# A change to a kernel

A Trainium2 kernel in Tile for eight cores. Each change is traced through the code before it is run; then its result is given, and at the end why.

## The inputs

From the reference program:

~~~python
D_MODEL = 1024
BATCH = 1
SEQ = 512
DEPTH = 1
N_MIXERS = 2
EPS = 1e-6
POOL_WINDOWS = (2, 4, 8, 16)
POOL_GROUPS = 4
POOL_GC = D_MODEL // POOL_GROUPS
MLSTM_HEADS = 8
MLSTM_DV = D_MODEL // MLSTM_HEADS
MLSTM_DQK = MLSTM_DV // 2
QK_W = MLSTM_HEADS * MLSTM_DQK
V_W = MLSTM_HEADS * MLSTM_DV
IN_W = 2 * QK_W + 2 * V_W + 2 * MLSTM_HEADS
CONV_K = 4
CHUNK = 64
N_GROUPS = 4
EXPERTS_PER_GROUP = 4
N_EXPERTS = N_GROUPS * EXPERTS_PER_GROUP
TOP_K = 2
D_FF_EXPERT = D_MODEL // 2
N_POOL = (DEPTH + N_MIXERS - 1) // N_MIXERS
N_MLSTM = DEPTH // N_MIXERS
kernel_name = "hybrid_pool_mlstm_hmoe"
_drawn_inputs = setup_float32
def setup_float32(seed: int = 0) -> dict:
    key = jax.random.key(0)
    ks = jax.random.split(key, 20)
    D = D_MODEL
    f32 = jnp.float32
    nrm = lambda k, shape, s: jax.random.normal(k, shape, f32) * s
    b_f = (jnp.tile(jnp.linspace(3.0, 6.0, MLSTM_HEADS, dtype=f32)[None], (N_MLSTM, 1))
           + nrm(ks[8], (N_MLSTM, MLSTM_HEADS), 0.1))
    return {
        "x": nrm(ks[0], (BATCH, SEQ, D), 1.0),
        "mix_norm": 1.0 + nrm(ks[1], (DEPTH, D), 0.02),
        "pool_w": nrm(ks[2], (N_POOL, POOL_GROUPS, POOL_GC, POOL_GC), POOL_GC ** -0.5),
        "pool_scale": 1.0 + nrm(ks[3], (N_POOL, D), 0.02),
        "w_in": nrm(ks[4], (N_MLSTM, D, IN_W), D ** -0.5),
        "conv_w": nrm(ks[5], (N_MLSTM, CONV_K, 2 * QK_W), CONV_K ** -0.5),
        "conv_b": nrm(ks[6], (N_MLSTM, 2 * QK_W), 0.01),
        "gate_bias_i": nrm(ks[7], (N_MLSTM, MLSTM_HEADS), 0.01),
        "gate_bias_f": b_f,
        "head_norm": 1.0 + nrm(ks[9], (N_MLSTM, V_W), 0.02),
        "w_out": nrm(ks[10], (N_MLSTM, V_W, D), V_W ** -0.5),
        "ffn_norm": 1.0 + nrm(ks[11], (DEPTH, D), 0.02),
        "w_group_router": nrm(ks[12], (DEPTH, D, N_GROUPS), D ** -0.5),
        "b_group_router": nrm(ks[13], (DEPTH, N_GROUPS), 0.01),
        "w_expert_router": nrm(ks[14], (DEPTH, D, N_EXPERTS), D ** -0.5),
        "b_expert_router": nrm(ks[15], (DEPTH, N_EXPERTS), 0.01),
        "w_gate": nrm(ks[16], (DEPTH, N_EXPERTS, D, D_FF_EXPERT), D ** -0.5),
        "w_up": nrm(ks[17], (DEPTH, N_EXPERTS, D, D_FF_EXPERT), D ** -0.5),
        "w_down": nrm(ks[18], (DEPTH, N_EXPERTS, D_FF_EXPERT, D), D_FF_EXPERT ** -0.5),
        "final_norm": 1.0 + nrm(ks[19], (D,), 0.02),
    }
def setup_float32(seed=0):
    import zlib
    import numpy as np
    out = dict(_drawn_inputs(seed))
    spreads = {}
    factors = {'b_group_router': 7.232,
     'b_expert_router': 19.464,
     'final_norm': 8.014,
     'pool_scale': 3.102,
     'ffn_norm': 3.166}
    for name, (base, spread) in spreads.items():
        noise = np.random.default_rng([zlib.crc32(name.encode()), seed]).standard_normal(out[name].shape)
        drawn = base * np.exp(spread * noise) if base else spread * noise
        out[name] = __import__('jax').numpy.asarray(drawn.astype(out[name].dtype))
    for name, factor in factors.items():
        out[name] = (out[name] * factor).astype(out[name].dtype)
    return out
def setup_inputs():
    return {k: jnp.asarray(v).astype(jnp.bfloat16) for k, v in setup_float32(0).items()}
~~~

## The kernel

This version passes the check below.

~~~python
import numpy as np
from concourse import bass, mybir
from concourse.libnrt import PhysicalAddress, logical_to_physical_core_id
from concourse.kernels.custom_comms.operand import get_peer_info
ALL = ("core_a", "core_b", "hbm")
BF = mybir.dt.bfloat16
F32 = mybir.dt.float32
ALU = mybir.AluOpType
ACTF = mybir.ActivationFunctionType
AX = mybir.AxisListType
POOL = mybir.EngineType.Pool
G8 = [list(range(8))]
D = 1024
T = 512
WINDOWS = (2, 4, 8, 16)
E = 96
ROWS = 32
EPS = 1e-6
def input_shard_spec():
    return {}
def _phys(arm, r):
    lg = arm.logical - arm.logical % 8 + r
    p = logical_to_physical_core_id(lg, arm.node_id_4, trn_type="TRN2")
    return PhysicalAddress.from_phys(p % 128, node_id=arm.node_id_4)
def _peer(arm, r):
    return get_peer_info(arm.pa, _phys(arm, r))
def _incs(arm, senders):
    return sum(
        bin(get_peer_info(_phys(arm, r), arm.pa).peer_dma_mask).count("1") for r in senders
    )
def _pool_matrix():
    b = np.zeros((2, 80, 4, 64), np.float32)
    for first in range(2):
        base = 0 if first == 0 else 64
        for gi, w in enumerate(WINDOWS):
            for t in range(64):
                cnt = min(base + t + 1, w)
                for dt in range(w):
                    src = t - dt
                    if src >= 0:
                        b[first, src, gi, t] += 1.0 / cnt
                    elif first == 1:
                        b[first, 80 + src, gi, t] += 1.0 / cnt
                b[first, t, gi, t] -= 1.0
    sel = np.zeros((2, 80, 64), np.float32)
    sel[0, 0:64] = np.eye(64)
    sel[1, 16:80] = np.eye(64)
    b = b.reshape(2, 80, 256)
    b[1] = np.concatenate([b[1, 64:80], b[1, 0:64]], 0)
    return np.concatenate([b, sel], 2).reshape(2 * 80, 320)
def _consts_bf():
    c = np.zeros((128, 608), np.float32)
    c[:, 0:128] = np.triu(np.ones((128, 128)), 1)
    c[:, 128:256] = 1.0
    c[:, 256:352] = np.arange(1, 97)[None, :]
    c[:, 352:608] = (np.arange(2)[:, None, None] * 16 + np.zeros((1, 8, 1)) + np.arange(16)[None, None, :]).reshape(1, 256)
    return c
def kernel(tc, ins, outs):
    import ml_dtypes
    nc = tc.nc
    out = outs[0][0]
    V, A, P, PE = nc.vector, nc.scalar, nc.gpsimd, nc.tensor
    x = ins["x"][0]
    cbf_d = nc.inline_tensor(_consts_bf().astype(ml_dtypes.bfloat16), name="cbf_d")
    id_d = nc.inline_tensor(np.eye(128).astype(ml_dtypes.bfloat16), name="id_d")
    b_d = nc.inline_tensor(_pool_matrix(), name="b_d")
    pid = nc.sync.partition_id()
    with tc.sbuf_pool(name="sb", bufs=1) as sb, tc.psum_pool(name="ps", bufs=1) as ps, tc.manual_schedule():
        def bank(i, shape, dt, name):
            return ps.tile(shape, dt, name=name, tag=f"b{i}")
        epst = sb.tile([128, 1], F32, name="epst")
        wz = sb.tile([128, 512], BF, name="wz")
        xts = sb.tile([128, 8, 128], BF, name="xts")
        dummy = sb.tile([1, 1], F32, name="dummy")
        V.memset(wz[:], 1.0)
        V.memset(epst[:], EPS)
        V.memset(xts[:, :, 80:128], 0.0)
        vpid = nc.vector.partition_id()
        dmb = [None]
        def warm(n, b=7):
            if not n:
                return
            if dmb[0] is None or dmb[0][0] != b:
                dmb[0] = (b, bank(b, [128, 512], F32, f"dmb{b}"))
            for _ in range(n):
                PE.matmul(dmb[0][1][:], lhsT=wz[:, 0:128], rhs=wz[:], start=True, stop=True)
        ident_t = sb.tile([128, 128], BF, name="ident")
        A.dma_start(ident_t[:], id_d[:, :])
        ident = ident_t[:]
        pw = [sb.tile([128, 4, 256], BF, name=f"pw{h}") for h in range(2)]
        def ld_pw(q, h):
            q.dma_start(pw[h][:], ins["pool_w"][0][2 * h:2 * h + 2].rearrange("g (k p) d -> p (g k) d", p=128))
        ld_pw(A, 0)
        A.activation(dummy[:], epst[0:1, :], ACTF.Sqrt)
        vecs = sb.tile([24, 128], BF, name="vecs")
        wrg = sb.tile([8, 128, 4], BF, name="wrg")
        rb = sb.tile([64, 20], BF, name="rb")
        wr = sb.tile([128, 8, 20], BF, name="wr")
        P.dma_start(wrg[:], ins["w_group_router"][0].rearrange("(k p) e -> k p e", p=128))
        P.dma_start(vecs[0:8, :], ins["ffn_norm"][0].rearrange("(k p) -> k p", p=128))
        P.dma_start(vecs[8:16, :], ins["pool_scale"][0].rearrange("(k p) -> k p", p=128))
        P.dma_start(vecs[16:24, :], ins["mix_norm"][0].rearrange("(k p) -> k p", p=128))
        P.dma_start(rb[:, 0:4], ins["b_group_router"][0:1, :].to_broadcast([64, 4]))
        P.dma_start(rb[:, 4:20], ins["b_expert_router"][0:1, :].to_broadcast([64, 16]))
        notfirst = (pid + 7) // 8
        xt = sb.tile([80, D], BF, name="xt")
        nc.sync.dma_start(xt[:], x[bass.ds((pid * 64 + 433 - notfirst * 16) % 433, 80), :])
        nc.sync.dma_start(wr[:, :, 4:20], ins["w_expert_router"][0].rearrange("(k p) e -> p k e", p=128))
        b_sb = sb.tile([80, 320], F32, name="b_sb")
        nc.sync.dma_start(b_sb[:], b_d[bass.ds(notfirst * 80, 80), :])
        ld_pw(nc.sync, 1)
        scb = sb.tile([128, D], BF, name="scb")
        nc.sync.dma_start(scb[:], ins["pool_scale"][0:1, :].to_broadcast([128, D]))
        cbf = sb.tile([128, 608], BF, name="cbf")
        nc.sync.dma_start(cbf[:], cbf_d[:, :])
        ffnb = sb.tile([64, D], BF, name="ffnb")
        nc.sync.dma_start(ffnb[:], ins["ffn_norm"][0:1, :].to_broadcast([64, D]))
        ustrict = cbf[:, 0:128]
        ones = cbf[:, 128:256]
        iotae = cbf[:, 256:352]
        iotas = cbf[:, 352:608]
        wg_d, wu_d, wd_d = ins["w_gate"][0], ins["w_up"][0], ins["w_down"][0]
        wg = [[sb.tile([128, 4, 512], BF, name=f"wg{e}{h}") for h in range(2)] for e in range(2)]
        wu = [[sb.tile([128, 4, 512], BF, name=f"wu{e}{h}") for h in range(2)] for e in range(2)]
        wd = [[sb.tile([128, 4, 512], BF, name=f"wd{e}{h}") for h in range(2)] for e in range(2)]
        e0 = pid * 2
        def ldw(t, src):
            nc.sync.dma_start(t[:], src.rearrange("(k p) f -> p k f", p=128))
        def ldh(t, src, h):
            ldw(t[h], src[h * 512:(h + 1) * 512, :])
        ldh(wg[0], wg_d[bass.ds(e0, 1)][0], 0)
        ldh(wg[0], wg_d[bass.ds(e0, 1)][0], 1)
        ldh(wu[0], wu_d[bass.ds(e0, 1)][0], 0)
        ldh(wu[0], wu_d[bass.ds(e0, 1)][0], 1)
        ldh(wg[1], wg_d[bass.ds(e0 + 1, 1)][0], 0)
        PIECES = ((0, 512), (512, 256), (768, 256))
        QUART = ((0, 0), (0, 256), (1, 0), (2, 0))
        xin = [sb.tile([128, 2, 512], BF, name=f"xin{h}") for h in range(2)]
        msk = sb.tile([128, 2, 16], BF, name="msk")
        win = sb.tile([128, 2, 16], BF, name="win")
        yret = [sb.tile([128, 2, n], BF, name=f"yret{o}") for o, n in PIECES]
        fin = [sb.tile([64, 8, 256], BF, name=f"fin{h}") for h in range(4)]
        def rsq(dst, a, b, c):
            if c is not None:
                V.tensor_scalar(b, b, c, None, op0=ALU.add)
            A.activation(dst, a, ACTF.Sqrt, bias=b)
            V.reciprocal(dst, dst)
        warm(6)
        junk = sb.tile([128, 512], BF, name="junk")
        junk2 = sb.tile([128, 512], BF, name="junk2")
        ssx = sb.tile([80, 2], F32, name="ssx")
        rx = sb.tile([80, 1], F32, name="rx")
        bp = sb.tile([80, 320], BF, name="bp")
        bpf = sb.tile([80, 256], F32, name="bpf")
        A.activation(junk[0:80, :], xt[:, 0:512], ACTF.Square, scale=1 / 32, accum_out=ssx[:, 0:1])
        V.scalar_tensor_tensor(junk2[0:80, :], xt[:, 512:1024], 1 / 1024, xt[:, 512:1024],
                               op0=ALU.mult, op1=ALU.mult, accum_out=ssx[:, 1:2])
        V.tensor_scalar(ssx[:, 1:2], ssx[:, 1:2], EPS, None, op0=ALU.add)
        A.activation(rx[:], ssx[:, 0:1], ACTF.Sqrt, bias=ssx[:, 1:2])
        pwt = [sb.tile([128, 4, 256], BF, name=f"pwt{h}") for h in range(2)]
        pwp = [bank(1 + hh, [128, 4, 256], BF, f"pwp{hh}") for hh in range(2)]
        def tr_pw(hh):
            for gd in range(4):
                g2, dd = gd // 2, gd % 2
                for kk in range(2):
                    PE.transpose(pwp[hh][:, gd, kk * 128:(kk + 1) * 128],
                                 pw[hh][:, g2 * 2 + kk, dd * 128:(dd + 1) * 128], ident)
        w1v = sb.tile([128, 2, 8, 20], F32, name="w1v")
        whl = sb.tile([128, 2, 8, 40], BF, name="whl")
        vc = sb.tile([128, 3, 8], F32, name="vc")
        mixc = vc[:, 2, :]
        tr_pw(0)
        vep = bank(3, [128, 3, 8], BF, "vep")
        wrp = bank(6, [128, 4, 8], BF, "wrp")
        PE.transpose(vep[:].rearrange("p a b -> p (a b)"), vecs[:], ident[0:24, 0:24])
        for e in range(4):
            PE.transpose(wrp[:, e, :], wrg[:, :, e], ident[0:8, 0:8])
        xtp = bank(0, [128, 8, 80], BF, "xtp")
        for k in range(8):
            PE.transpose(xtp[:, k, :], xt[:, k * 128:(k + 1) * 128], ident[0:80, 0:80])
        V.tensor_copy(vc[:], vep[:])
        V.tensor_copy(bp[:, 256:320], b_sb[:, 256:320])
        V.tensor_tensor(vc[:, 1, :], vc[:, 1, :], vc[:, 0, :], op=ALU.mult)
        V.tensor_copy(wr[:, :, 0:4], wrp[:].rearrange("p e k -> p k e"))
        V.reciprocal(rx[:], rx[:])
        A.copy(pwt[0][:], pwp[0][:])
        A.copy(xts[:, :, 0:80], xtp[:])
        hps = [bank(4 + h, [64, 512], F32, f"hps{h}") for h in range(2)]
        ssh = sb.tile([64, 2], F32, name="ssh")
        rh = sb.tile([64, 1], F32, name="rh")
        for h in range(2):
            PE.matmul(hps[h][:], lhsT=bp[:, 256:320], rhs=xt[:, h * 512:(h + 1) * 512], start=True, stop=False)
        tr_pw(1)
        A.copy(pwt[1][:], pwp[1][:])
        V.tensor_tensor(w1v[:, 1], wr[:], vc[:, 1, :].unsqueeze(2).to_broadcast([128, 8, 20]), op=ALU.mult)
        V.tensor_scalar(bp[:, 0:256], b_sb[:, 0:256], rx[:], None, op0=ALU.mult)
        V.tensor_copy(whl[:, 1, :, 0:20], w1v[:, 1])
        V.tensor_tensor(w1v[:, 0], wr[:], vc[:, 0, :].unsqueeze(2).to_broadcast([128, 8, 20]), op=ALU.mult)
        V.tensor_tensor(whl[:, 1, :, 20:40], w1v[:, 1], whl[:, 1, :, 0:20], op=ALU.subtract)
        V.tensor_copy(whl[:, 0, :, 0:20], w1v[:, 0])
        A.activation(bpf[:], b_sb[:, 0:256], ACTF.Copy, scale=rx[:])
        pws = [sb.tile([128, 2, 2, 256], BF, name=f"pws{h}") for h in range(2)]
        scb4 = scb[:].rearrange("p (g d) -> p g d", g=4).unsqueeze(2).to_broadcast([128, 4, 2, 256])
        def mk_pws(eng, h):
            eng.tensor_tensor(pws[h][:], pw[h][:].rearrange("p (g k) d -> p g k d", k=2),
                              scb4[:, 2 * h:2 * h + 2], op=ALU.mult)
        mk_pws(P, 0)
        ptp = bank(3, [128, 8, 64], F32, "ptp")
        for k in range(8):
            PE.matmul(ptp[:, k, :], lhsT=xt[:, k * 128:(k + 1) * 128],
                      rhs=bp[:, (k // 2) * 64:(k // 2 + 1) * 64], start=True, stop=True)
        pts = sb.tile([128, 8, 64], BF, name="pts")
        V.tensor_tensor(pts[:], ptp[:], mixc.unsqueeze(2).to_broadcast([128, 8, 64]), op=ALU.mult)
        mk_pws(V, 1)
        V.tensor_tensor(whl[:, 0, :, 20:40], w1v[:, 0], whl[:, 0, :, 0:20], op=ALU.subtract)
        warm(2)
        def mix(h):
            for g2 in range(2):
                for kk in range(2):
                    PE.matmul(hps[h][:, g2 * 256:(g2 + 1) * 256], lhsT=pts[:, (h * 2 + g2) * 2 + kk, :],
                              rhs=pws[h][:, g2, kk, :], start=False, stop=(g2 == 1 and kk == 1))
            A.activation(junk[0:64, :], hps[h][:], ACTF.Square, scale=1 / 32, accum_out=ssh[:, h:h + 1])
        mps = bank(6, [128, 8, 20], F32, "mps")
        for g in range(4):
            for kk in range(2):
                n = 0
                for dd in range(2):
                    for w in range(2):
                        PE.matmul(mps[:, g * 2 + kk, :],
                                  lhsT=pwt[g // 2][:, (g % 2) * 2 + dd, kk * 128:(kk + 1) * 128],
                                  rhs=whl[:, 1, g * 2 + dd, 20 * w:20 * w + 20], start=(n == 0), stop=(n == 3))
                        n += 1
        mix(1)
        mix(0)
        w2 = sb.tile([128, 8, 20], F32, name="w2")
        w2hl = sb.tile([128, 8, 40], BF, name="w2hl")
        V.tensor_tensor(w2[:], mps[:], mixc.unsqueeze(2).to_broadcast([128, 8, 20]), op=ALU.mult)
        V.tensor_copy(w2hl[:, :, 0:20], w2[:])
        V.tensor_tensor(w2hl[:, :, 20:40], w2[:], w2hl[:, :, 0:20], op=ALU.subtract)
        V.tensor_scalar(ssh[:, 1:2], ssh[:, 1:2], EPS, None, op0=ALU.add)
        ups = bank(0, [128, 4, 20], F32, "ups")
        ups4 = bank(1, [128, 20], F32, "ups4")
        for k in range(8):
            for i in range(2):
                PE.matmul(ups[:, k // 2, :], lhsT=xts[:, k, :], rhs=w2hl[:, k, 20 * i:20 * i + 20],
                          start=(k % 2 == 0 and i == 0), stop=(k % 2 == 1 and i == 1))
        for k in range(8):
            for i in range(2):
                PE.matmul(ups4[:], lhsT=xts[:, k, :], rhs=whl[:, 0, k, 20 * i:20 * i + 20],
                          start=(k == 0 and i == 0), stop=(k == 7 and i == 1))
        us = sb.tile([80, 4, 20], F32, name="us")
        us4 = sb.tile([80, 20], F32, name="us4")
        V.tensor_copy(us[:], ups[0:80])
        V.tensor_copy(us4[:], ups4[0:80])
        lps = bank(2, [64, 20], F32, "lps")
        for g in range(4):
            PE.matmul(lps[:], lhsT=bpf[:, g * 64:(g + 1) * 64], rhs=us[:, g, :], start=(g == 0), stop=False)
        PE.matmul(lps[:], lhsT=b_sb[:, 256:320], rhs=us4[:], start=False, stop=True)
        xn = sb.tile([64, D], BF, name="xn")
        hr = sb.tile([64, D], BF, name="hr")
        lg = sb.tile([64, 20], F32, name="lg")
        rsq(rh[:], ssh[:, 0:1], ssh[:, 1:2], None)
        for h in (1, 0):
            sl = slice(h * 512, h * 512 + 512)
            A.activation(hr[:, sl], hps[h][:], ACTF.Copy, scale=rh[:])
            P.tensor_tensor(xn[:, sl], hr[:, sl], ffnb[:, sl], op=ALU.mult)
        A.activation(dummy[:], epst[0:1, :], ACTF.Exp)
        warm(7)
        V.scalar_tensor_tensor(lg[:], lps[:], rh[:], rb[:], op0=ALU.mult, op1=ALU.add)
        ngm = sb.tile([64, 1], F32, name="ngm")
        V.tensor_reduce(ngm[:], lg[:, 0:4], axis=AX.X, op=ALU.max, negate=True)
        gex = sb.tile([64, 4], F32, name="gex")
        gsum = sb.tile([64, 1], F32, name="gsum")
        A.activation(gex[:], lg[:, 0:4], ACTF.Exp, bias=ngm[:], accum_out=gsum[:])
        gneg = sb.tile([64, 4], F32, name="gneg")
        V.tensor_scalar(gneg[:], lg[:, 0:4], ngm[:], 0.0, op0=ALU.add, op1=ALU.is_lt)
        elm = sb.tile([64, 4, 4], F32, name="elm")
        V.scalar_tensor_tensor(elm[:], gneg[:].unsqueeze(2).to_broadcast([64, 4, 4]), -1e30,
                               lg[:, 4:20].rearrange("p (a b) -> p a b", a=4), op0=ALU.mult, op1=ALU.add)
        elf = elm[:].rearrange("p a b -> p (a b)")
        m8 = sb.tile([64, 8], F32, name="m8")
        pmx = sb.tile([64, 8], F32, name="pmx")
        V.tensor_reduce(pmx[:], elm[:].rearrange("p a (c b) -> p (a c) b", b=2), axis=AX.X, op=ALU.max)
        V.max(m8[:], elf)
        mask8 = sb.tile([64, 8], BF, name="mask8")
        V.tensor_scalar(mask8[:], pmx[:], m8[:, 1:2], None, op0=ALU.is_ge)
        pps = bank(0, [64, 8], F32, "pps")
        c8 = sb.tile([64, 8], BF, name="c8")
        V.tensor_scalar(c8[:], pmx[:], m8[:, 1:2], 64.0, op0=ALU.is_lt, op1=ALU.mult)
        PE.matmul(pps[:], lhsT=ustrict[0:64, 0:64], rhs=mask8[:], start=True, stop=False)
        PE.matmul(pps[:], lhsT=ident[0:64, 0:64], rhs=c8[:], start=False, stop=True)
        warm(0)
        nm1 = sb.tile([64, 1], F32, name="nm1")
        V.tensor_scalar(nm1[:], m8[:, 0:1], -1.0, None, op0=ALU.mult)
        sel16 = sb.tile([64, 16], BF, name="sel16")
        V.tensor_scalar(sel16[:], elf, m8[:, 1:2], None, op0=ALU.is_ge)
        eex = sb.tile([64, 16], F32, name="eex")
        A.activation(eex[:], elf, ACTF.Exp, bias=nm1[:])
        pd = sb.tile([64, 2, 8, 16], BF, name="pd")
        V.tensor_tensor(pd[:], iotas[0:64, :].rearrange("p (j s q) -> p j s q", j=2, s=8),
                        pps[:].unsqueeze(1).unsqueeze(3).to_broadcast([64, 2, 8, 16]), op=ALU.is_equal)
        ovf = sb.tile([128, 8], F32, name="ovf")
        ovo = sb.tile([64, 1], BF, name="ovo")
        V.scalar_tensor_tensor(ovf[0:64, :], pps[:], float(ROWS) - 0.5, mask8[:], op0=ALU.is_ge, op1=ALU.mult)
        V.tensor_reduce(ovo[:], ovf[0:64, :], axis=AX.X, op=ALU.max)
        def pdj(j):
            return pd[:, j].rearrange("p s q -> p (s q)")
        def a2a(cc, dst, src, sem):
            return cc.remote_dma_broadcast_einops(
                dst, src, remote_sem=sem, rearrange="R (S p) j c -> S (R p) j c", sizes={"p": 16})
        hf = sb.tile([64, D], BF, name="hf")
        ovb = sb.tile([128, 1], BF, name="ovb")
        fl1 = sb.tile([1, 4], F32, name="fl1")
        flg = sb.tile([1, 8, 4], F32, name="flg")
        fli = sb.tile([1, 1], mybir.dt.int32, name="fli")
        msnd = sb.tile([128, 2, 16], BF, name="msnd")
        wsnd = sb.tile([128, 2, 16], BF, name="wsnd")
        xsnd = [sb.tile([128, 2, 512], BF, name=f"xsnd{h}") for h in range(2)]
        pret = sb.tile([128, 2, 64], BF, name="pret")
        fnb = sb.tile([64, D], BF, name="fnb")
        mk = sb.tile([128, 2, 2], BF, name="mk")
        pos = sb.tile([128, 2, 2], BF, name="pos")
        pg = sb.tile([128, 2, 2, E], BF, name="pg")
        wmc = sb.tile([128, 2, 2], BF, name="wmc")
        xe = [sb.tile([128, 2, 2, E], BF, name=f"xe{kp}") for kp in range(4)]
        def slots():
            V.tensor_copy(mk[:], msk[:, :, bass.ds(vpid * 2, 2)])
            qps = bank(0, [128, 2, 2], F32, "qps")
            PE.matmul(qps[:, 0, :], lhsT=ustrict, rhs=mk[:, 0, :], start=True, stop=True)
            PE.matmul(qps[:, 1, :], lhsT=ustrict, rhs=mk[:, 1, :], start=True, stop=False)
            PE.matmul(qps[:, 1, :], lhsT=ones, rhs=mk[:, 0, :], start=False, stop=True)
            prp = bank(1, [128, 2, 64], BF, "prp")
            for j in range(2):
                PE.transpose(prp[:, j, :], pdj(j), ident[0:64, 0:64])
            A.copy(pret[:], prp[:])
            warm(5)
            V.scalar_tensor_tensor(pos[:], qps[:], 1.0, mk[:], op0=ALU.add, op1=ALU.mult)
            V.tensor_tensor(pg[:], iotae.unsqueeze(1).unsqueeze(1).to_broadcast([128, 2, 2, E]),
                            pos[:].unsqueeze(3).to_broadcast([128, 2, 2, E]), op=ALU.is_equal)
        def gather(kp):
            xps = bank(2 + kp, [128, 2, 2 * E], F32, f"xps{kp}")
            for k2 in range(2):
                k = kp * 2 + k2
                for j in range(2):
                    PE.matmul(xps[:, k2, :], lhsT=xin[k // 4][:, j, (k % 4) * 128:(k % 4 + 1) * 128],
                              rhs=pg[:, j].rearrange("p e s -> p (e s)"), start=(j == 0), stop=(j == 1))
            (A.copy if kp % 2 == 0 else V.tensor_copy)(
                xe[kp][:].rearrange("p k e s -> p k (e s)"), xps[:])
        with tc.collective(replica_groups=G8, shared_outs=[msk[:], win[:], xin[0][:], xin[1][:], flg[:]], sems=5,
                           stream="disp") as cc:
            sps = [[bank((1, 2, 3, 6)[h * 2 + j], [128, 512], F32, f"sps{h}{j}") for j in range(2)] for h in range(2)]
            def rows(src, name):
                t = bank(0, [128, 2, 16], F32, name)
                for j in range(2):
                    PE.matmul(t[:, j, :], lhsT=pdj(j), rhs=src, start=True, stop=True)
                return t
            def disp(h):
                for j in range(2):
                    PE.matmul(sps[h][j][:], lhsT=pdj(j), rhs=xn[:, h * 512:(h + 1) * 512], start=True, stop=True)
            mps_ = rows(sel16[:], "mrow")
            disp(1)
            A.copy(msnd[:], mps_[:])
            im = a2a(cc, msk[:], msnd[:], cc.sems[0])
            disp(0)
            warm(5)
            A.copy(xsnd[1][:, 0, :], sps[1][0][:])
            V.tensor_copy(xsnd[1][:, 1, :], sps[1][1][:])
            i2 = a2a(cc, xin[1][:], xsnd[1][:], cc.sems[2])
            A.copy(xsnd[0][:, 0, :], sps[0][0][:])
            V.tensor_copy(xsnd[0][:, 1, :], sps[0][1][:])
            i1 = a2a(cc, xin[0][:], xsnd[0][:], cc.sems[1])
            e2 = sb.tile([64, 16], F32, name="e2")
            esum = sb.tile([64, 1], F32, name="esum")
            V.scalar_tensor_tensor(e2[:], elf, m8[:, 1:2], eex[:], op0=ALU.is_ge, op1=ALU.mult, accum_out=esum[:])
            rden = sb.tile([64, 1], F32, name="rden")
            V.tensor_tensor(rden[:], esum[:], gsum[:], op=ALU.mult)
            V.reciprocal(rden[:], rden[:])
            comb = sb.tile([64, 16], BF, name="comb")
            V.tensor_scalar(comb[:], e2[:], rden[:], None, op0=ALU.mult)
            wps = rows(comb[:], "wrow")
            A.copy(wsnd[:], wps[:])
            i0 = a2a(cc, win[:], wsnd[:], cc.sems[3])
            V.tensor_copy(wg[1][1][0:1, 0, 0:1], xsnd[0][0:1, 1, 0:1])
            ldh(wg[1], wg_d[bass.ds(e0 + 1, 1)][0], 1)
            ldh(wu[1], wu_d[bass.ds(e0 + 1, 1)][0], 0)
            ldh(wu[1], wu_d[bass.ds(e0 + 1, 1)][0], 1)
            for e, h in ((0, 0), (0, 1), (1, 0), (1, 1)):
                ldw(wd[e][h], wd_d[bass.ds(e0 + e, 1)][0][:, h * 512:(h + 1) * 512])
            nc.sync.dma_start(fnb[:], ins["final_norm"][:].unsqueeze(0).to_broadcast([64, D]))
            for h in range(2):
                A.copy(hf[:, h * 512:(h + 1) * 512], hps[h][:])
            cc.wait_inc(cc.sems[0], im, acquire=[msk[:]])
            cc.wait_inc(cc.sems[2], i2, acquire=[xin[1][:]])
            cc.wait_inc(cc.sems[1], i1, acquire=[xin[0][:]])
            cc.wait_inc(cc.sems[3], i0, acquire=[win[:]])
            slots()
            for kp in (2, 3):
                gather(kp)
            V.tensor_reduce(ovf[:, 0:1], pos[:].rearrange("p a b -> p (a b)"), axis=AX.X, op=ALU.max)
            V.tensor_scalar(ovb[:], ovf[:, 0:1], float(E), None, op0=ALU.is_gt)
            flp = bank(1, [1, 1], F32, "flp")
            PE.matmul(flp[:], lhsT=ovb[:], rhs=ones[:, 0:1], start=True, stop=False)
            PE.matmul(flp[:], lhsT=ovo[:], rhs=ones[0:64, 0:1], start=False, stop=True)
            for kp in (0, 1):
                gather(kp)
            V.memset(fl1[:], 0.0)
            V.tensor_copy(fl1[:, 0:1], flp[:])
            fi = cc.remote_dma_broadcast_einops(flg[:], fl1[:], remote_sem=cc.sems[4], repeat="R p f -> S p R f")
            cc.wait_inc(cc.sems[4], fi, acquire=[flg[:]])
        for h in range(4):
            P.memset(fin[h][:], 0.0)
        cps = bank(0, [E, 2, 2, 128], BF, "cps")
        for e in range(2):
            for j in range(2):
                PE.transpose(cps[:, e, j, :], pg[:, j, e, :], ident)
        cmb = sb.tile([E, 2, 2, 128], BF, name="cmb")
        A.copy(cmb[:], cps[:])
        act = [[sb.tile([128, 2, E], BF, name=f"act{e}{fp}") for fp in range(2)] for e in range(2)]
        th = sb.tile([128, 2, 4, E], F32, name="th")
        t1 = sb.tile([128, 2, 4, E], F32, name="t1")
        for e in range(2):
            for fp in range(2):
                bb = ((6, 7), (2, 3))[fp] if e == 0 else ((0, 1), (6, 7))[fp]
                hg = bank(bb[0], [128, 2, E], F32, f"hg{e}{fp}")
                hu = bank(bb[1], [128, 2, E], F32, f"hu{e}{fp}")
                for dst, w in ((hg, wg[e]), (hu, wu[e])):
                    for f2 in range(2):
                        ft = fp * 2 + f2
                        for k in (4, 5, 6, 7, 0, 1, 2, 3):
                            PE.matmul(dst[:, f2, :], lhsT=w[k // 4][:, k % 4, ft * 128:(ft + 1) * 128],
                                      rhs=xe[k // 2][:, k % 2, e, :], start=(k == 4), stop=(k == 3))
                if e == 1 and fp == 0:
                    V.tensor_reduce(ovf[0:1, 0:1], flg[:].rearrange("p a b -> p (a b)"), axis=AX.X, op=ALU.max)
                    V.tensor_copy(fli[:], ovf[0:1, 0:1])
                if e == 0 and fp == 0:
                    V.tensor_copy(wmc[:], win[:, :, bass.ds(vpid * 2, 2)])
                    wcp = bank(4, [E, 2], F32, "wcp")
                    for e_ in range(2):
                        for j in range(2):
                            PE.matmul(wcp[:, e_:e_ + 1], lhsT=pg[:, j, e_, :], rhs=wmc[:, j, e_:e_ + 1], start=(j == 0), stop=(j == 1))
                    wcol = sb.tile([E, 2], F32, name="wcol")
                    V.tensor_scalar(wcol[:], wcp[:], 0.5, None, op0=ALU.mult)
                fs = slice(fp * 2, fp * 2 + 2)
                A.activation(th[:, e, fs], hg[:], ACTF.Tanh, scale=0.5)
                V.scalar_tensor_tensor(t1[:, e, fs], th[:, e, fs], 1.0, hg[:], op0=ALU.add, op1=ALU.mult)
                V.tensor_tensor(act[e][fp][:], t1[:, e, fs], hu[:], op=ALU.mult)
        A.activation(dummy[:], epst[0:1, :], ACTF.Sqrt)
        def fallback():
            rv_ = nc.values_load(fli[0:1, 0:1], min_val=0, max_val=1024)
            with tc.If(rv_ > 0):
                xnt = sb.tile([128, 8, 64], BF, name="xnt")
                fg = sb.tile([128, 8, 512], BF, name="fg")
                fu = sb.tile([128, 8, 512], BF, name="fu")
                fd = sb.tile([128, 4, D], BF, name="fd")
                fth = sb.tile([128, 256], F32, name="fth")
                fact = sb.tile([128, 4, 64], BF, name="fact")
                fcb = sb.tile([64, 16], F32, name="fcb")
                yacc = sb.tile([64, D], F32, name="yacc")
                xnp = bank(2, [128, 8, 64], BF, "xnp")
                for k in range(8):
                    PE.transpose(xnp[:, k, :], xn[:, k * 128:(k + 1) * 128], ident[0:64, 0:64])
                V.tensor_copy(xnt[:], xnp[:])
                V.tensor_scalar(fcb[:], comb[:], 0.5, None, op0=ALU.mult)
                V.memset(yacc[:], 0.0)
                with tc.For_i(0, 16, 1) as ei:
                    nc.sync.dma_start(fg[:], wg_d[bass.ds(ei, 1)][0].rearrange("(k p) f -> p k f", p=128))
                    nc.sync.dma_start(fu[:], wu_d[bass.ds(ei, 1)][0].rearrange("(k p) f -> p k f", p=128))
                    nc.sync.dma_start(fd[:], wd_d[bass.ds(ei, 1)][0].rearrange("(k p) f -> p k f", p=128))
                    fgp = bank(4, [128, 4, 64], F32, "fgp")
                    fup = bank(5, [128, 4, 64], F32, "fup")
                    for dst, w in ((fgp, fg), (fup, fu)):
                        for ft in range(4):
                            for k in range(8):
                                PE.matmul(dst[:, ft, :], lhsT=w[:, k, ft * 128:(ft + 1) * 128], rhs=xnt[:, k, :],
                                          start=(k == 0), stop=(k == 7))
                    A.activation(fth[:], fgp[:].rearrange("p a b -> p (a b)"), ACTF.Tanh, scale=0.5)
                    V.scalar_tensor_tensor(fth[:], fth[:], 1.0, fgp[:].rearrange("p a b -> p (a b)"),
                                           op0=ALU.add, op1=ALU.mult)
                    V.tensor_tensor(fact[:].rearrange("p a b -> p (a b)"), fth[:],
                                    fup[:].rearrange("p a b -> p (a b)"), op=ALU.mult)
                    for h in range(2):
                        fyp = bank(6 + h, [64, 512], F32, f"fyp{h}")
                        for q in range(4):
                            PE.matmul(fyp[:], lhsT=fact[:, q, :], rhs=fd[:, q, h * 512:(h + 1) * 512],
                                      start=(q == 0), stop=(q == 3))
                        V.scalar_tensor_tensor(yacc[:, h * 512:(h + 1) * 512], fyp[:], fcb[:, bass.ds(ei, 1)],
                                               yacc[:, h * 512:(h + 1) * 512], op0=ALU.mult, op1=ALU.add)
                V.tensor_tensor(hf[:], hf[:], yacc[:], op=ALU.add)
                V.memset(pret[:], 0.0)
                A.activation(dummy[:], epst[0:1, :], ACTF.Sqrt)
        ye = [[sb.tile([E, n], BF, name=f"ye{e}{o}") for o, n in PIECES] for e in range(2)]
        ysnd = [sb.tile([128, 2, n], BF, name=f"ysnd{o}") for o, n in PIECES]
        vpp = [None] * 4
        with tc.collective(replica_groups=G8, shared_outs=[t[:] for t in yret], sems=3, stream="ret") as cc:
            ysp = [None] * 3
            def down(e, o, n, b):
                yep = bank(b, [E, n], F32, f"yep{e}{o}")
                for q in range(4):
                    PE.matmul(yep[:], lhsT=act[e][q // 2][:, q % 2, :], rhs=wd[e][o // 512][:, q, o % 512:o % 512 + n],
                              start=(q == 0), stop=(q == 3))
                return yep
            def ev(eng, dst, src, e):
                if eng is A:
                    A.activation(dst, src, ACTF.Copy, scale=wcol[:, e:e + 1])
                else:
                    V.tensor_scalar(dst, src, wcol[:, e:e + 1], None, op0=ALU.mult)
            def comb_rows(e, i, js=(0, 1)):
                for j in js:
                    PE.matmul(ysp[i][j][:], lhsT=cmb[:, e, j, :], rhs=ye[e][i][:], start=(e == 0), stop=(e == 1))
            def send(i):
                V.tensor_copy(ysnd[i][:, 0, :], ysp[i][0][:])
                A.copy(ysnd[i][:, 1, :], ysp[i][1][:])
                return a2a(cc, yret[i][:], ysnd[i][:], cc.sems[i])
            def mk(i, j, b):
                return bank(b, [128, PIECES[i][1]], F32, f"ysp{i}{j}")
            ya = down(0, 0, 512, 4)
            ev(A, ye[0][0][:], ya[:], 0)
            yb = down(0, 512, 512, 5)
            ev(V, ye[0][1][:], yb[:, 0:256], 0)
            ev(V, ye[0][2][:], yb[:, 256:512], 0)
            ysp[0] = [mk(0, 0, 0), mk(0, 1, 1)]
            ysp[1] = [mk(1, 0, 2), mk(1, 1, 3)]
            ya = down(1, 0, 512, 6)
            ev(A, ye[1][0][:], ya[:], 1)
            comb_rows(0, 0)
            comb_rows(0, 1)
            comb_rows(1, 0)
            i0 = send(0)
            yb = down(1, 512, 256, 4)
            ev(V, ye[1][1][:], yb[:], 1)
            ysp[2] = [mk(2, 0, 7), None]
            comb_rows(0, 2, (0,))
            yc = down(1, 768, 256, 5)
            ysp[2][1] = mk(2, 1, 6)
            comb_rows(1, 1)
            ev(A, ye[1][2][:], yc[:], 1)
            comb_rows(0, 2, (1,))
            comb_rows(1, 2)
            i1 = send(1)
            i2 = send(2)
            fallback()
            for q in range(4):
                vpp[q] = bank((0, 1, 5, 3)[q], [64, 256], F32, f"vp{q}")
                PE.matmul(vpp[q][:], lhsT=ident[0:64, 0:64], rhs=hf[:, q * 256:(q + 1) * 256], start=True, stop=False)
            warm(0, b=4)
            cc.wait_inc(cc.sems[0], i0, acquire=[yret[0][:]])
            cc.wait_inc(cc.sems[1], i1, acquire=[yret[1][:]])
            cc.wait_inc(cc.sems[2], i2, acquire=[yret[2][:]])
        ssv = sb.tile([64, 4], F32, name="ssv")
        rv = sb.tile([64, 1], F32, name="rv")
        rva = sb.tile([64, 1], F32, name="rva")
        vf = [sb.tile([64, 256], BF, name=f"vf{q}") for q in range(4)]
        vs = sb.tile([64, 256], F32, name="vs")
        for q, (i, o) in enumerate(QUART):
            for j in range(2):
                PE.matmul(vpp[q][:], lhsT=pret[:, j, :], rhs=yret[i][:, j, o:o + 256], start=False, stop=(j == 1))
        def sq(q):
            A.activation(junk[0:64, 0:256], vpp[q][:], ACTF.Square, scale=1 / 32, accum_out=ssv[:, q:q + 1])
        def vmul(q):
            V.tensor_tensor(vf[q][:], vpp[q][:], fnb[:, q * 256:(q + 1) * 256], op=ALU.mult)
        sq(0)
        V.tensor_copy(vs[:], vpp[1][:])
        V.scalar_tensor_tensor(junk2[0:64, 0:256], vs[:], 1 / 1024, vs[:], op0=ALU.mult, op1=ALU.mult,
                               accum_out=ssv[:, 1:2])
        P.tensor_tensor(vf[1][:], vs[:], fnb[:, 256:512], op=ALU.mult)
        V.tensor_scalar(rva[:], ssv[:, 0:1], ssv[:, 1:2], EPS, op0=ALU.add, op1=ALU.add)
        sq(2)
        V.tensor_tensor(rva[:], rva[:], ssv[:, 2:3], op=ALU.add)
        sq(3)
        A.activation(rv[:], ssv[:, 3:4], ACTF.Sqrt, bias=rva[:])
        vmul(0)
        V.reciprocal(rv[:], rv[:])
        with tc.collective(replica_groups=G8, shared_outs=[f[:] for f in fin], sems=4, stream="fin") as cc:
            def move(hs, first):
                for arm in tc.SwitchCoreId([POOL], n=128):
                    r = arm.logical % 8
                    if r:
                        pr = _peer(arm, 0)
                        for h in hs:
                            cc.remote_dma(fin[h][:, r, :], fin[h][:, 0, :], remote_sem=cc.sems[h], pid=pr.peer_pid,
                                          routing_id=pr.peer_routing_id, dma_engine_mask=pr.peer_dma_mask)
                    else:
                        if first:
                            cc.wait_entry_barrier(synchronizes=[f[:] for f in fin])
                        for h in hs:
                            cc.wait_inc(cc.sems[h], _incs(arm, range(1, 8)), acquire=[fin[h][:]])
            A.activation(fin[1][:, 0, :], vf[1][:], ACTF.Copy, scale=rv[:])
            V.tensor_scalar(fin[0][:, 0, :], vf[0][:], rv[:], None, op0=ALU.mult)
            for q in (2, 3):
                V.scalar_tensor_tensor(fin[q][:, 0, :], vpp[q][:], rv[:], fnb[:, q * 256:(q + 1) * 256],
                                       op0=ALU.mult, op1=ALU.mult)
            move((0, 1, 2, 3), True)
        for h in range(4):
            nc.sync.dma_start(out[:, h * 256:(h + 1) * 256].rearrange("(r p) c -> p r c", r=8), fin[h][:])
~~~

## The check

Each version is built for the chip and then run in the instruction-level simulator with its race detector on. The run must end, and the outputs must be finite and agree with the reference within bounds. A version can fail by a data race, a semaphore race, a deadlock, NaN or inf, wrong values, a read of memory that it has not written, or a refusal by the build. The simulator fills memory that was never written with NaN and refuses most reads of bytes that still belong to an earlier tile. Tile gives a tile its slot at its first write; tiles of one tag take their slots in the order in which the code first writes them, while other ready work may be reordered; a deadlock over slots is found when the kernel is built.

## Change 1, to the kernel above

~~~diff
--- before.py
+++ after.py
@@ -323,20 +323,6 @@
         pg = sb.tile([128, 2, 2, E], BF, name="pg")
         wmc = sb.tile([128, 2, 2], BF, name="wmc")
         xe = [sb.tile([128, 2, 2, E], BF, name=f"xe{kp}") for kp in range(4)]
-        def slots():
-            V.tensor_copy(mk[:], msk[:, :, bass.ds(vpid * 2, 2)])
-            qps = bank(0, [128, 2, 2], F32, "qps")
-            PE.matmul(qps[:, 0, :], lhsT=ustrict, rhs=mk[:, 0, :], start=True, stop=True)
-            PE.matmul(qps[:, 1, :], lhsT=ustrict, rhs=mk[:, 1, :], start=True, stop=False)
-            PE.matmul(qps[:, 1, :], lhsT=ones, rhs=mk[:, 0, :], start=False, stop=True)
-            prp = bank(1, [128, 2, 64], BF, "prp")
-            for j in range(2):
-                PE.transpose(prp[:, j, :], pdj(j), ident[0:64, 0:64])
-            A.copy(pret[:], prp[:])
-            warm(5)
-            V.scalar_tensor_tensor(pos[:], qps[:], 1.0, mk[:], op0=ALU.add, op1=ALU.mult)
-            V.tensor_tensor(pg[:], iotae.unsqueeze(1).unsqueeze(1).to_broadcast([128, 2, 2, E]),
-                            pos[:].unsqueeze(3).to_broadcast([128, 2, 2, E]), op=ALU.is_equal)
         def gather(kp):
             xps = bank(2 + kp, [128, 2, 2 * E], F32, f"xps{kp}")
             for k2 in range(2):
@@ -346,7 +332,7 @@
                               rhs=pg[:, j].rearrange("p e s -> p (e s)"), start=(j == 0), stop=(j == 1))
             (A.copy if kp % 2 == 0 else V.tensor_copy)(
                 xe[kp][:].rearrange("p k e s -> p k (e s)"), xps[:])
-        with tc.collective(replica_groups=G8, shared_outs=[msk[:], win[:], xin[0][:], xin[1][:], flg[:]], sems=5,
+        with tc.collective(replica_groups=G8, shared_outs=[msk[:], win[:], xin[0][:], xin[1][:]], sems=4,
                            stream="disp") as cc:
             sps = [[bank((1, 2, 3, 6)[h * 2 + j], [128, 512], F32, f"sps{h}{j}") for j in range(2)] for h in range(2)]
             def rows(src, name):
@@ -362,24 +348,17 @@
             A.copy(msnd[:], mps_[:])
             im = a2a(cc, msk[:], msnd[:], cc.sems[0])
             disp(0)
-            warm(5)
+            prp = bank(0, [128, 2, 64], BF, "prp")
+            for j in range(2):
+                PE.transpose(prp[:, j, :], pdj(j), ident[0:64, 0:64])
+            warm(3)
             A.copy(xsnd[1][:, 0, :], sps[1][0][:])
             V.tensor_copy(xsnd[1][:, 1, :], sps[1][1][:])
             i2 = a2a(cc, xin[1][:], xsnd[1][:], cc.sems[2])
             A.copy(xsnd[0][:, 0, :], sps[0][0][:])
             V.tensor_copy(xsnd[0][:, 1, :], sps[0][1][:])
             i1 = a2a(cc, xin[0][:], xsnd[0][:], cc.sems[1])
-            e2 = sb.tile([64, 16], F32, name="e2")
-            esum = sb.tile([64, 1], F32, name="esum")
-            V.scalar_tensor_tensor(e2[:], elf, m8[:, 1:2], eex[:], op0=ALU.is_ge, op1=ALU.mult, accum_out=esum[:])
-            rden = sb.tile([64, 1], F32, name="rden")
-            V.tensor_tensor(rden[:], esum[:], gsum[:], op=ALU.mult)
-            V.reciprocal(rden[:], rden[:])
-            comb = sb.tile([64, 16], BF, name="comb")
-            V.tensor_scalar(comb[:], e2[:], rden[:], None, op0=ALU.mult)
-            wps = rows(comb[:], "wrow")
-            A.copy(wsnd[:], wps[:])
-            i0 = a2a(cc, win[:], wsnd[:], cc.sems[3])
+            A.copy(pret[:], prp[:])
             V.tensor_copy(wg[1][1][0:1, 0, 0:1], xsnd[0][0:1, 1, 0:1])
             ldh(wg[1], wg_d[bass.ds(e0 + 1, 1)][0], 1)
             ldh(wu[1], wu_d[bass.ds(e0 + 1, 1)][0], 0)
@@ -387,29 +366,37 @@
             for e, h in ((0, 0), (0, 1), (1, 0), (1, 1)):
                 ldw(wd[e][h], wd_d[bass.ds(e0 + e, 1)][0][:, h * 512:(h + 1) * 512])
             nc.sync.dma_start(fnb[:], ins["final_norm"][:].unsqueeze(0).to_broadcast([64, D]))
+            e2 = sb.tile([64, 16], F32, name="e2")
+            esum = sb.tile([64, 1], F32, name="esum")
+            V.scalar_tensor_tensor(e2[:], elf, m8[:, 1:2], eex[:], op0=ALU.is_ge, op1=ALU.mult, accum_out=esum[:])
+            rden = sb.tile([64, 1], F32, name="rden")
+            V.tensor_tensor(rden[:], esum[:], gsum[:], op=ALU.mult)
+            V.reciprocal(rden[:], rden[:])
+            cc.wait_inc(cc.sems[0], im, acquire=[msk[:]])
+            V.tensor_copy(mk[:], msk[:, :, bass.ds(vpid * 2, 2)])
+            comb = sb.tile([64, 16], BF, name="comb")
+            V.tensor_scalar(comb[:], e2[:], rden[:], None, op0=ALU.mult)
+            qps = bank(1, [128, 2, 2], F32, "qps")
+            PE.matmul(qps[:, 0, :], lhsT=ustrict, rhs=mk[:, 0, :], start=True, stop=True)
+            PE.matmul(qps[:, 1, :], lhsT=ustrict, rhs=mk[:, 1, :], start=True, stop=False)
+            PE.matmul(qps[:, 1, :], lhsT=ones, rhs=mk[:, 0, :], start=False, stop=True)
+            wps = rows(comb[:], "wrow")
+            V.scalar_tensor_tensor(pos[:], qps[:], 1.0, mk[:], op0=ALU.add, op1=ALU.mult)
+            V.tensor_tensor(pg[:], iotae.unsqueeze(1).unsqueeze(1).to_broadcast([128, 2, 2, E]),
+                            pos[:].unsqueeze(3).to_broadcast([128, 2, 2, E]), op=ALU.is_equal)
+            A.copy(wsnd[:], wps[:])
+            i0 = a2a(cc, win[:], wsnd[:], cc.sems[3])
             for h in range(2):
                 A.copy(hf[:, h * 512:(h + 1) * 512], hps[h][:])
-            cc.wait_inc(cc.sems[0], im, acquire=[msk[:]])
+            warm(3)
             cc.wait_inc(cc.sems[2], i2, acquire=[xin[1][:]])
             cc.wait_inc(cc.sems[1], i1, acquire=[xin[0][:]])
             cc.wait_inc(cc.sems[3], i0, acquire=[win[:]])
-            slots()
-            for kp in (2, 3):
-                gather(kp)
-            V.tensor_reduce(ovf[:, 0:1], pos[:].rearrange("p a b -> p (a b)"), axis=AX.X, op=ALU.max)
-            V.tensor_scalar(ovb[:], ovf[:, 0:1], float(E), None, op0=ALU.is_gt)
-            flp = bank(1, [1, 1], F32, "flp")
-            PE.matmul(flp[:], lhsT=ovb[:], rhs=ones[:, 0:1], start=True, stop=False)
-            PE.matmul(flp[:], lhsT=ovo[:], rhs=ones[0:64, 0:1], start=False, stop=True)
-            for kp in (0, 1):
-                gather(kp)
-            V.memset(fl1[:], 0.0)
-            V.tensor_copy(fl1[:, 0:1], flp[:])
-            fi = cc.remote_dma_broadcast_einops(flg[:], fl1[:], remote_sem=cc.sems[4], repeat="R p f -> S p R f")
-            cc.wait_inc(cc.sems[4], fi, acquire=[flg[:]])
         for h in range(4):
             P.memset(fin[h][:], 0.0)
-        cps = bank(0, [E, 2, 2, 128], BF, "cps")
+        for kp in (2, 3, 0, 1):
+            gather(kp)
+        cps = bank(1, [E, 2, 2, 128], BF, "cps")
         for e in range(2):
             for j in range(2):
                 PE.transpose(cps[:, e, j, :], pg[:, j, e, :], ident)
@@ -418,33 +405,6 @@
         act = [[sb.tile([128, 2, E], BF, name=f"act{e}{fp}") for fp in range(2)] for e in range(2)]
         th = sb.tile([128, 2, 4, E], F32, name="th")
         t1 = sb.tile([128, 2, 4, E], F32, name="t1")
-        for e in range(2):
-            for fp in range(2):
-                bb = ((6, 7), (2, 3))[fp] if e == 0 else ((0, 1), (6, 7))[fp]
-                hg = bank(bb[0], [128, 2, E], F32, f"hg{e}{fp}")
-                hu = bank(bb[1], [128, 2, E], F32, f"hu{e}{fp}")
-                for dst, w in ((hg, wg[e]), (hu, wu[e])):
-                    for f2 in range(2):
-                        ft = fp * 2 + f2
-                        for k in (4, 5, 6, 7, 0, 1, 2, 3):
-                            PE.matmul(dst[:, f2, :], lhsT=w[k // 4][:, k % 4, ft * 128:(ft + 1) * 128],
-                                      rhs=xe[k // 2][:, k % 2, e, :], start=(k == 4), stop=(k == 3))
-                if e == 1 and fp == 0:
-                    V.tensor_reduce(ovf[0:1, 0:1], flg[:].rearrange("p a b -> p (a b)"), axis=AX.X, op=ALU.max)
-                    V.tensor_copy(fli[:], ovf[0:1, 0:1])
-                if e == 0 and fp == 0:
-                    V.tensor_copy(wmc[:], win[:, :, bass.ds(vpid * 2, 2)])
-                    wcp = bank(4, [E, 2], F32, "wcp")
-                    for e_ in range(2):
-                        for j in range(2):
-                            PE.matmul(wcp[:, e_:e_ + 1], lhsT=pg[:, j, e_, :], rhs=wmc[:, j, e_:e_ + 1], start=(j == 0), stop=(j == 1))
-                    wcol = sb.tile([E, 2], F32, name="wcol")
-                    V.tensor_scalar(wcol[:], wcp[:], 0.5, None, op0=ALU.mult)
-                fs = slice(fp * 2, fp * 2 + 2)
-                A.activation(th[:, e, fs], hg[:], ACTF.Tanh, scale=0.5)
-                V.scalar_tensor_tensor(t1[:, e, fs], th[:, e, fs], 1.0, hg[:], op0=ALU.add, op1=ALU.mult)
-                V.tensor_tensor(act[e][fp][:], t1[:, e, fs], hu[:], op=ALU.mult)
-        A.activation(dummy[:], epst[0:1, :], ACTF.Sqrt)
         def fallback():
             rv_ = nc.values_load(fli[0:1, 0:1], min_val=0, max_val=1024)
             with tc.If(rv_ > 0):
@@ -491,7 +451,41 @@
         ye = [[sb.tile([E, n], BF, name=f"ye{e}{o}") for o, n in PIECES] for e in range(2)]
         ysnd = [sb.tile([128, 2, n], BF, name=f"ysnd{o}") for o, n in PIECES]
         vpp = [None] * 4
-        with tc.collective(replica_groups=G8, shared_outs=[t[:] for t in yret], sems=3, stream="ret") as cc:
+        with tc.collective(replica_groups=G8, shared_outs=[t[:] for t in yret] + [flg[:]], sems=4, stream="ret") as cc:
+            for e in range(2):
+                for fp in range(2):
+                    bb = ((6, 7), (2, 3))[fp] if e == 0 else ((0, 1), (6, 7))[fp]
+                    hg = bank(bb[0], [128, 2, E], F32, f"hg{e}{fp}")
+                    hu = bank(bb[1], [128, 2, E], F32, f"hu{e}{fp}")
+                    for dst, w in ((hg, wg[e]), (hu, wu[e])):
+                        for f2 in range(2):
+                            ft = fp * 2 + f2
+                            for k in (4, 5, 6, 7, 0, 1, 2, 3):
+                                PE.matmul(dst[:, f2, :], lhsT=w[k // 4][:, k % 4, ft * 128:(ft + 1) * 128],
+                                          rhs=xe[k // 2][:, k % 2, e, :], start=(k == 4), stop=(k == 3))
+                    if e == 0 and fp == 0:
+                        V.tensor_copy(wmc[:], win[:, :, bass.ds(vpid * 2, 2)])
+                        wcp = bank(4, [E, 2], F32, "wcp")
+                        for e_ in range(2):
+                            for j in range(2):
+                                PE.matmul(wcp[:, e_:e_ + 1], lhsT=pg[:, j, e_, :], rhs=wmc[:, j, e_:e_ + 1], start=(j == 0), stop=(j == 1))
+                        wcol = sb.tile([E, 2], F32, name="wcol")
+                        V.tensor_scalar(wcol[:], wcp[:], 0.5, None, op0=ALU.mult)
+                        V.tensor_reduce(ovf[:, 0:1], pos[:].rearrange("p a b -> p (a b)"), axis=AX.X, op=ALU.max)
+                        V.tensor_scalar(ovb[:], ovf[:, 0:1], float(E), None, op0=ALU.is_gt)
+                    if e == 0 and fp == 1:
+                        flp = bank(5, [1, 1], F32, "flp")
+                        PE.matmul(flp[:], lhsT=ovb[:], rhs=ones[:, 0:1], start=True, stop=False)
+                        PE.matmul(flp[:], lhsT=ovo[:], rhs=ones[0:64, 0:1], start=False, stop=True)
+                        V.memset(fl1[:], 0.0)
+                        V.tensor_copy(fl1[:, 0:1], flp[:])
+                        fi = cc.remote_dma_broadcast_einops(flg[:], fl1[:], remote_sem=cc.sems[3], repeat="R p f -> S p R f")
+                        cc.wait_inc(cc.sems[3], fi, acquire=[flg[:]])
+                    fs = slice(fp * 2, fp * 2 + 2)
+                    A.activation(th[:, e, fs], hg[:], ACTF.Tanh, scale=0.5)
+                    V.scalar_tensor_tensor(t1[:, e, fs], th[:, e, fs], 1.0, hg[:], op0=ALU.add, op1=ALU.mult)
+                    V.tensor_tensor(act[e][fp][:], t1[:, e, fs], hu[:], op=ALU.mult)
+            A.activation(dummy[:], epst[0:1, :], ACTF.Sqrt)
             ysp = [None] * 3
             def down(e, o, n, b):
                 yep = bank(b, [E, n], F32, f"yep{e}{o}")
@@ -525,6 +519,8 @@
             comb_rows(0, 0)
             comb_rows(0, 1)
             comb_rows(1, 0)
+            V.tensor_reduce(ovf[0:1, 0:1], flg[:].rearrange("p a b -> p (a b)"), axis=AX.X, op=ALU.max)
+            V.tensor_copy(fli[:], ovf[0:1, 0:1])
             i0 = send(0)
             yb = down(1, 512, 256, 4)
             ev(V, ye[1][1][:], yb[:], 1)
@@ -550,25 +546,30 @@
         rv = sb.tile([64, 1], F32, name="rv")
         rva = sb.tile([64, 1], F32, name="rva")
         vf = [sb.tile([64, 256], BF, name=f"vf{q}") for q in range(4)]
-        vs = sb.tile([64, 256], F32, name="vs")
+        vs = sb.tile([64, 256], BF, name="vs")
+        bst = sb.tile([64, 6], F32, name="bst")
+        bag = sb.tile([64, 2], F32, name="bag")
         for q, (i, o) in enumerate(QUART):
             for j in range(2):
                 PE.matmul(vpp[q][:], lhsT=pret[:, j, :], rhs=yret[i][:, j, o:o + 256], start=False, stop=(j == 1))
         def sq(q):
             A.activation(junk[0:64, 0:256], vpp[q][:], ACTF.Square, scale=1 / 32, accum_out=ssv[:, q:q + 1])
-        def vmul(q):
-            V.tensor_tensor(vf[q][:], vpp[q][:], fnb[:, q * 256:(q + 1) * 256], op=ALU.mult)
+        def vmul(q, eng):
+            eng.tensor_tensor(vf[q][:], vpp[q][:], fnb[:, q * 256:(q + 1) * 256], op=ALU.mult)
         sq(0)
-        V.tensor_copy(vs[:], vpp[1][:])
-        V.scalar_tensor_tensor(junk2[0:64, 0:256], vs[:], 1 / 1024, vs[:], op0=ALU.mult, op1=ALU.mult,
-                               accum_out=ssv[:, 1:2])
+        vmul(0, V)
+        A.copy(vs[:], vpp[1][:])
+        V.bn_stats(bst[:], vpp[1][:])
+        V.bn_aggr(bag[:], bst[:])
         P.tensor_tensor(vf[1][:], vs[:], fnb[:, 256:512], op=ALU.mult)
-        V.tensor_scalar(rva[:], ssv[:, 0:1], ssv[:, 1:2], EPS, op0=ALU.add, op1=ALU.add)
         sq(2)
-        V.tensor_tensor(rva[:], rva[:], ssv[:, 2:3], op=ALU.add)
+        V.scalar_tensor_tensor(rva[:], bag[:, 0:1], bag[:, 0:1], bag[:, 1:2], op0=ALU.mult, op1=ALU.add)
+        V.tensor_scalar(rva[:], rva[:], 0.25, ssv[:, 0:1], op0=ALU.mult, op1=ALU.add)
+        V.tensor_scalar(rva[:], rva[:], ssv[:, 2:3], EPS, op0=ALU.add, op1=ALU.add)
         sq(3)
         A.activation(rv[:], ssv[:, 3:4], ACTF.Sqrt, bias=rva[:])
-        vmul(0)
+        vmul(2, V)
+        vmul(3, V)
         V.reciprocal(rv[:], rv[:])
         with tc.collective(replica_groups=G8, shared_outs=[f[:] for f in fin], sems=4, stream="fin") as cc:
             def move(hs, first):
@@ -584,11 +585,10 @@
                             cc.wait_entry_barrier(synchronizes=[f[:] for f in fin])
                         for h in hs:
                             cc.wait_inc(cc.sems[h], _incs(arm, range(1, 8)), acquire=[fin[h][:]])
-            A.activation(fin[1][:, 0, :], vf[1][:], ACTF.Copy, scale=rv[:])
-            V.tensor_scalar(fin[0][:, 0, :], vf[0][:], rv[:], None, op0=ALU.mult)
-            for q in (2, 3):
-                V.scalar_tensor_tensor(fin[q][:, 0, :], vpp[q][:], rv[:], fnb[:, q * 256:(q + 1) * 256],
-                                       op0=ALU.mult, op1=ALU.mult)
+            for q in (1, 3):
+                A.activation(fin[q][:, 0, :], vf[q][:], ACTF.Copy, scale=rv[:])
+            for q in (0, 2):
+                V.tensor_scalar(fin[q][:, 0, :], vf[q][:], rv[:], None, op0=ALU.mult)
             move((0, 1, 2, 3), True)
         for h in range(4):
             nc.sync.dma_start(out[:, h * 256:(h + 1) * 256].rearrange("(r p) c -> p r c", r=8), fin[h][:])
~~~

### Trace

1. The hunks in order.
 - `slots()` is deleted. Its work (`mk`, `qps`, `prp`, `pret`, `pos`, `pg`) is moved inline.
 - "disp" drops `flg` from `shared_outs` and goes from 5 semaphores to 4.
 - `prp` moves to bank 0 after `disp(0)`; `warm(5)` becomes `warm(3)`; `pret` is copied after send `i1`.
 - The `comb` chain moves below the weight loads. The `sems[0]` wait moves ahead of `mk`, and `qps` goes to bank 1. `wrow` and send `i0` now follow that wait. A `warm(3)` is added.
 - Gathers run after the collective in order 2, 3, 0, 1. `cps` moves from bank 0 to bank 1.
 - The gate/up loop moves inside "ret", which gets 4 semaphores and `flg`. `flp` goes to bank 5, and the flag uses `sems[3]`.
 - The `flg` reduction and `fli` move to just before `send(0)`.
 - The tail gets `bn_stats`/`bn_aggr`, a BF `vs`, `vf[2]` and `vf[3]`, and a new engine split for the `fin` writes.

2. Does bank 0 chain correctly? Its occupants from `pps` on are `pps`, `mrow`, `prp`, `wrow`, `hg10`, `ysp00`, `vp0`. `pps` is last read by `pd` and the `ovf` product, both emitted before the collective. `mrow` is read by `A.copy(msnd[:], mps_[:])` before the `prp` transposes. `prp` is read by `A.copy(pret[:], prp[:])`. On ACT that copy stands behind `xsnd[1]` and `xsnd[0]`, which need only `disp(1)` and `disp(0)`; those matmuls precede the transposes on PE. `wrow` comes after that copy and is read by `A.copy(wsnd[:], wps[:])`. Every release stands before the next first write in program order, so no cycle forms here.

3. Bank 1, from `sps00` on: `sps00`, `qps`, `cps`, `hu10`, `ysp01`, `vp1`. `sps00` is drained by the `xsnd[0][:, 0, :]` copy, `qps` by the `pos` instruction, and `cps` by `A.copy(cmb[:], cps[:])`, which remains as context. Inside `qps`, the `start=True` of column group 1 clears bits over the bank, but group 0 is already complete, and the Trainium skill's PSUM page says only bits are cleared, not data. Group 1 then accumulates on its own columns, so the prefix counts survive.

4. Banks 2 to 5. The gathers take banks 4, 5, 2, 3. Banks 4 and 5 held `hps0` and `hps1`, whose last readers are the `hf` copies, emitted before the gathers. Bank 2 held `sps01` and bank 3 `sps10`, both read by the `xsnd` copies. Next, `wcp` takes bank 4 after the ACT copy of `xps2`. `hg01`/`hu01` take 2 and 3 after `xps0` and `xps1` are copied. `flp` takes 5 after V's copy of `xps3`. Then `yep00` takes 4 after `wcol`, and `yep0512` takes 5 after `fl1` reads `flp`. Both readers are emitted earlier.

5. Banks 6 and 7. `sps11` in bank 6 is read by the V copy into `xsnd[1]`; `hg00` follows. Bank 7 is `dmb7`, whose last use is the new `warm(3)`; `hu00` follows. Does any later `warm` touch the old `dmb7` tile? The only one left is `warm(0, b=4)`, which returns at `if not n`. No stale use remains.

6. Can the early wait deadlock? Order is `im`, `i2`, `i1` sends, then the `sems[0]` wait, then `i0`. Meeting `sems[0]` on a core needs every peer's `im`, which needs `msnd` from `sel16` and `pd`. No peer's `im` stands behind a `cc.wait_inc` in this collective. V stalls at `V.tensor_copy(mk[:], msk...)`, then runs `comb`; `wrow` and `i0` follow. The remaining waits `i2`, `i1`, `i0` have all their sends above them. The send `i0` after the `sems[0]` wait is fine in dataflow terms, since that wait counts only `im`, which stands above it on all eight cores.

7. Semaphore indices. "disp" uses 0 (`msk`), 2 (`xin1`), 1 (`xin0`), 3 (`win`): four, matching `sems=4`. "ret" uses `sems[i]` for i in 0..2 and `sems[3]` for the flag: four. Each takes one message kind, so no wait can be met by another's increments. `flg` appears in the `shared_outs` of "ret" and nowhere else as a remote target.

8. Flag path. At e=0, fp=0 V writes `ovf[:, 0:1]` from `pos` and then `ovb`. At e=0, fp=1 PE multiplies `ovb` and `ovo`; V clears `fl1` and copies `flp`; the send and the wait follow. The operands are all written earlier: `ovo` before the collectives, `ones` by DMA. V's reduction of `flg` stands after `comb_rows(1, 0)` and before `send(0)`. Does a peer's flag depend on anyone's `send(0)`? No: the send of `fi` stands before `down(0, 0, 512, 4)` on every core. `fli` is written before `fallback()` loads it. `ovf[0:1, 0:1]` is overwritten only after `ovb` read it, on the same engine.

9. Reads across the collective boundary. `xin` is acquired in "disp" and gathered after it. `win` is acquired before `wmc`. `pg` is written before gathers, `cps` and `wcp`. `comb` exists before `fallback()` uses it. `pret` is written in "disp" and read by the last matmuls; the fallback's `V.memset(pret[:], 0.0)` comes after that write and before those matmuls. `act` is complete before `down`, and `th`/`t1` are unchanged. `wg[1][1]` keeps its gate write before its DMA.

10. Tail arithmetic. `bst` is [64, 6] and `bag` [64, 2]. The skill does not give the layout of these outputs; with the usual mean and population variance, `bag0*bag0 + bag1` is the mean square over 256 columns, and times 0.25 is the sum over 1024. Adding `ssv[:, 0:1]`, `ssv[:, 2:3]`, EPS, and then `ssv[:, 3:4]` through the Sqrt gives all four quarters once each. `ssv[:, 1:2]` is no longer written; is it read? No instruction names it, so no NaN arises there.

11. Operand legality. `bn_stats` has one PSUM input, 256 columns within one bank. `vmul` has one PSUM and one SBUF input. The skill's PSUM page limits VectorE to one PSUM tensor input, which holds. `P.tensor_tensor(vf[1]...)` reads `vs` and `fnb`, both SBUF. The immediate 0.25 with a pointer scalar is a mixed pair; an immediate is fp32 and the pointer is fp32.

12. PSUM collisions in the tail. `sq(0)` on ACT and `vmul(0, V)` share bank 0; `A.copy(vs)` and `V.bn_stats` share bank 1. Both are pairs of two engines on one tile, which Tile serialises. `vmul(2)` and `vmul(3)` follow their `sq` calls the same way. Order across engines: V's `rva` waits on `sq(2)`, ACT's Sqrt waits on `rva`, V's reciprocal waits on the Sqrt; no loop.

13. Precision. `vf[2]`, `vf[3]` and `vs` add a bf16 rounding before a bf16 output. Magnitudes are ordinary and the statistic of quarter 1 comes from the fp32 PSUM, so the extra error is about one bf16 rounding. Space shrinks by 512 bytes for `vs` and grows by 64 for `bst` and `bag`, each padded to 32.

14. Weighing. No fault stands. The riskiest new access is the flag exchange inside "ret", closed by `cc.wait_inc(cc.sems[3], fi, acquire=[flg[:]])` ahead of the reduction. What remains open is the unseen collective code and the statistics layout. The forecast is a pass.

Verdict before the run: it passes the check (chance of passing: 84 in 100).

### Result

The version passed the check.

## Why change 1 passed

A near version deadlocked:

~~~text
concourse.bass_interp.DeadlockException: Deadlock detected!
Tile prp_442 (needed by I-443, InstMatmult from kernel.py::353) is waiting for a slot of tag 'b7' of pool 'ps' (bufs=1); all of that tag's slots are held by dmb7_169.
If the tiles on a line above must be live at the same time, raise bufs= for their tag or give some of them another tag.
Core 0, ins I-444, InstMatmult from kernel.py::353 deadlocked waiting for instruction I-443, InstMatmult from kernel.py::353 to start in instruction I-444
Core 0, ins I-445, InstMatmult from kernel.py::86 deadlocked waiting for instruction I-444, InstMatmult from kernel.py::353 to start in instruction I-445
[cut]
~~~

From that version to this one:

~~~diff
--- before.py
+++ after.py
@@ -349,5 +349,5 @@
             im = a2a(cc, msk[:], msnd[:], cc.sems[0])
             disp(0)
-            prp = bank(7, [128, 2, 64], BF, "prp")
+            prp = bank(0, [128, 2, 64], BF, "prp")
             for j in range(2):
                 PE.transpose(prp[:, j, :], pdj(j), ident[0:64, 0:64])
@@ -359,4 +359,5 @@
             V.tensor_copy(xsnd[0][:, 1, :], sps[0][1][:])
             i1 = a2a(cc, xin[0][:], xsnd[0][:], cc.sems[1])
+            A.copy(pret[:], prp[:])
             V.tensor_copy(wg[1][1][0:1, 0, 0:1], xsnd[0][0:1, 1, 0:1])
             ldh(wg[1], wg_d[bass.ds(e0 + 1, 1)][0], 1)
@@ -386,8 +387,7 @@
             A.copy(wsnd[:], wps[:])
             i0 = a2a(cc, win[:], wsnd[:], cc.sems[3])
-            A.copy(pret[:], prp[:])
             for h in range(2):
                 A.copy(hf[:, h * 512:(h + 1) * 512], hps[h][:])
-            warm(3, b=0)
+            warm(3)
             cc.wait_inc(cc.sems[2], i2, acquire=[xin[1][:]])
             cc.wait_inc(cc.sems[1], i1, acquire=[xin[0][:]])
~~~

The easiest place to break was the slot for `prp`, because `warm` caches its tile: while `dmb[0][0]` is 7, every `warm(n)` writes the same `dmb7`, so bank 7 stays held until the last such call.

In the near version, `prp = bank(7, ...)` was first written just before `warm(3)`. The message shows the result: `prp_442` waits for tag 'b7', held by `dmb7_169`; I-445, the `kernel.py::86` matmul (likely that `warm(3)`), waits behind I-444, which waits behind I-443, the first `prp` transpose. `dmb7` cannot be released before its later use, and that use stands behind `prp` on PE. The rule comes from the message and the slot statement: one slot per tag (bufs=1), taken at the first write.

`prp = bank(0, ...)` avoids this. Bank 0's earlier tile `mrow` has its only reader, `A.copy(msnd[:], mps_[:])`, before the transposes. The choice needs `A.copy(pret[:], prp[:])` early: left behind `A.copy(wsnd[:], wps[:])` it would likely have closed a second cycle through `wrow`, also bank 0 (not run). The default `warm(3)` stays in `dmb7`, whose last use precedes `hu00`.

On a chip. No chip run of this version is shown, and a pass in the simulator leaves that open.

The trace in hindsight. The forecast was right. Steps 2 and 5 decided it: step 2 released `prp` before `wrow`, and step 5 placed `dmb7`'s last use before `hu00`. Recounted: gather banks 4, 5, 2, 3; four semaphores in each of "disp" and "ret"; 256/1024 = 0.25; `vs` down 512 bytes, `bst` and `bag` up 32 + 32 = 64 with padding. Step 10 rested on a guessed statistics layout, which the matching values support within the check's bounds; step 14's unseen collective code is settled for the simulator only. Step 14 named the flag exchange as the riskiest access, though the near version's failure lay in the bank of `prp`.

To carry over. When a tile moves to another PSUM tag with bufs=1, list every later write to the tile now holding that tag, including writes through a cached helper such as `warm`, and check that its last use precedes the new tile's first write. Also check that the new tile's reader stands before the next tile of that tag is needed.
